# A change to a kernel

A Trainium2 kernel in raw Bass for eight cores. Each change is traced through the code before it is run; then its result is given, and at the end why.

## The inputs

From the reference program:

~~~python
D_MODEL = 1024
BATCH = 8
SEQ = 2048
DEPTH = 1
HEAD_DIM = 64
ATTN_GROUPS = ((128, 1), (512, 4), (2048, 16))
HEADS_PER_GROUP = 8
N_HEADS = HEADS_PER_GROUP * len(ATTN_GROUPS)
ATTN_WIDTH = N_HEADS * HEAD_DIM
ATTN_OUT = HEADS_PER_GROUP * HEAD_DIM
POOL_WINDOWS = (2, 4, 8, 16)
POOL_WIDTH = D_MODEL // 2
POOL_GROUP = POOL_WIDTH // len(POOL_WINDOWS)
D_FF = ((8 * D_MODEL // 3 + 255) // 256) * 256
ROPE_THETA = 10000.0
RMS_EPS = 1e-6
Q_BLOCK = 64
NEG_INF = -1e30
IN_SPLITS = (POOL_WIDTH, ATTN_WIDTH, ATTN_WIDTH, ATTN_WIDTH, D_MODEL, D_MODEL)
IN_WIDTH = sum(IN_SPLITS)
kernel_name = "hybrid_pool_dilated_attn_gated_encoder"
def setup_inputs(seed: int = 0) -> dict:
    key = jax.random.key(seed)
    ks = jax.random.split(key, 16)
    f32 = jnp.float32
    def w(k, shape, fan_in):
        return jax.random.normal(k, shape, f32) * (fan_in ** -0.5)
    def gain(k):
        return 1.0 + 0.05 * jax.random.normal(k, (DEPTH, D_MODEL), f32)
    return {
        "x": jax.random.normal(ks[0], (BATCH, SEQ, D_MODEL), f32),
        "norm_mix_pre": gain(ks[1]),
        "w_in": w(ks[2], (DEPTH, D_MODEL, IN_WIDTH), D_MODEL),
        "w_pool_grp": w(ks[3], (DEPTH, len(POOL_WINDOWS), POOL_GROUP, POOL_GROUP), POOL_GROUP),
        "pool_scale": 1.0 + 0.1 * jax.random.normal(ks[4], (DEPTH, POOL_WIDTH), f32),
        "w_pool_br": w(ks[5], (DEPTH, POOL_WIDTH, D_MODEL), POOL_WIDTH),
        "w_attn_br": w(ks[6], (DEPTH, ATTN_OUT, D_MODEL), ATTN_OUT),
        "w_out": w(ks[7], (DEPTH, D_MODEL, D_MODEL), D_MODEL),
        "norm_mix_post": gain(ks[8]),
        "norm_ffn_pre": gain(ks[9]),
        "w_ffn_gate": w(ks[10], (DEPTH, D_MODEL, D_FF), D_MODEL),
        "w_ffn_up": w(ks[11], (DEPTH, D_MODEL, D_FF), D_MODEL),
        "w_ffn_down": w(ks[12], (DEPTH, D_FF, D_MODEL), D_FF),
        "norm_ffn_post": gain(ks[13]),
    }
~~~

## The kernel

This version passes the check below. Parts that the changes do not touch are left out, as marked.

~~~python
import numpy as np
from contextlib import ExitStack
import concourse.bass as bass
import concourse.mybir as mybir
from concourse.bass_utils import run_bass_kernel_spmd
F32 = mybir.dt.float32
BF16 = mybir.dt.bfloat16
ALU = mybir.AluOpType
AF = mybir.ActivationFunctionType
S = 2048
D = 1024
NT = 16
# ... lines 13 to 19 left out
class Tracker:
# ... lines 21 to 47 left out
    def _waits(self, eng, deps):
        need = {}
        for (s, v) in deps:
            if eng == "pe" and s == "pe":
                continue
            if s == "pe" and v > self.cnt["pe"]:
                raise AssertionError("wait on a future PE mark")
            if self.seen[eng].get(s, 0) < v:
                need[s] = max(need.get(s, 0), v)
        for s, v in need.items():
            self.seen[eng][s] = v
            sem = self.sem[s]
            self.log.append((eng, "wait", s, v))
            self.q[eng].append(lambda e, sem=sem, v=v: e.wait_ge(sem, v))
# ... lines 62 to 68 left out
    def op(self, eng, fn, reads=(), writes=(), mark=True):
# ... lines 70 to 73 left out
        if mark:
            self.cnt[eng] += 1
            sem = self.sem[eng]
            self.q[eng].append(lambda e, fn=fn, sem=sem: fn(e).then_inc(sem, 1))
# ... lines 78 to 83 left out
    def dma(self, qeng, key, fn, reads=(), writes=()):
# ... lines 85 to 89 left out
        self.q[qeng].append(lambda e, fn=fn, sem=sem: fn(e).then_inc(sem, 16))
# ... lines 91 to 95 left out
    def inherit(self, new, old):
        got = {}
        for o in old:
            t = self.lastw.get(o)
            for s, v in ([t] if t else []) + list(self.readers.get(o, {}).items()):
                got[s] = max(got.get(s, 0), v)
        for n in new:
            d = self.readers.setdefault(n, {})
            for s, v in got.items():
                d[s] = max(d.get(s, 0), v)
# ... lines 106 to 109 left out
def build_program(dbg=None, stop_after=99):
# ... lines 111 to 114 left out
    w_in = din("w_in", (D, 7168))
# ... lines 116 to 119 left out
    w_out = din("w_out", (D, D))
# ... lines 121 to 131 left out
    if dbg:
        for name, shape in dbg.items():
            dbg_out[name] = nc.dram_tensor("dbg_" + name, list(shape), F32, kind="ExternalOutput").ap()
    with ExitStack() as es:
        arena = es.enter_context(nc.sbuf_tensor("arena", [128, ARENA_WORDS], F32))
        ps = es.enter_context(nc.psum_tensor("ps", [128, 4096], F32))
        tk = Tracker(nc, es)
        _CACHE['tk'] = tk
        def f32v(off, n):
            return arena[:, off:off + n]
        def bfv(off, nwords):
            return arena[:, off:off + nwords].bitcast(BF16)
        def bank(k, n=1):
            return ps[:, k * 512:(k + n) * 512]
        def MM(out, lhsT, rhs, start=True, stop=True, reads=(), writes=(), mark=False, shared=False):
            if shared:
                tk.op("pe", lambda e: e.matmul(out, lhsT=lhsT, rhs=rhs, start=start, stop=stop, skip_group_check=True),
                      reads, writes, mark)
            else:
                tk.op("pe", lambda e: e.matmul(out, lhsT=lhsT, rhs=rhs, start=start, stop=stop), reads, writes, mark)
        def TR(out, in_, reads=(), writes=(), mark=False):
            tk.op("pe", lambda e: e.transpose(out, in_, ident), reads, writes, mark)
        def ACT(out, in_, func, reads=(), writes=(), scale=None, accum_out=None):
            kw = {}
            if scale is not None:
                kw["scale"] = scale
            if accum_out is not None:
                kw["accum_out"] = accum_out
            tk.op("act", lambda e: e.activation(out=out, in_=in_, func=func, **kw), reads, writes)
        def TT(out, in0, in1, op, reads=(), writes=(), eng="dve"):
            tk.op(eng, lambda e: e.tensor_tensor(out=out, in0=in0, in1=in1, op=op), reads, writes)
        def STT(out, in0, scalar, in1, op0, op1, reads=(), writes=()):
            tk.op("dve", lambda e: e.scalar_tensor_tensor(out=out, in0=in0, scalar=scalar, in1=in1, op0=op0, op1=op1),
                  reads, writes)
        def TS(out, in0, s1, s2, op0, op1=None, reads=(), writes=()):
# ... lines 167 to 171 left out
        def VCOPY(out, in_, reads=(), writes=()):
            tk.op("dve", lambda e: e.tensor_copy(out=out, in_=in_), reads, writes)
        def RCP(out, in_, reads=(), writes=()):
            tk.op("dve", lambda e: e.reciprocal(out=out, in_=in_), reads, writes)
        def MEMSET(out, val, reads=(), writes=()):
            tk.op("dve", lambda e: e.memset(out, val), reads, writes)
        def DMA(qeng, key, out, in_, reads=(), writes=()):
            tk.dma(qeng, key, lambda e: e.dma_start(out=out, in_=in_), reads, writes)
        dump_n = [0]
        def DUMP(name, src, res):
            if name in dbg_out:
                tk.barrier()
                dst = dbg_out[name]
                DMA("pool", "c0", dst, src, reads=res, writes=("dbg" + name,))
                tk.barrier()
        O_HT = 0
        O_C1 = 8192
        O_SM = 13312
        A = 13824
        hT = bfv(O_HT, 8192).rearrange("p (c t) -> p c t", c=8)
        smbf = bfv(O_SM, 352)
        rotR = smbf[:, 0:128]
# ... lines 194 to 198 left out
        O_V = A + 8192
        O_QK = A + 20480
        O_WR = A + 28672
        O_WV = A + 32768
        O_CS = A + 34816
        oattnT = bfv(A, 4096).rearrange("p (j t) -> p j t", j=4)
        mixedT = bfv(A + 4096, 4096).rearrange("p (g t) -> p g t", g=4)
        stat_i = [0]
        epsb = stat[:, 120:121]
        MEMSET(epsb, EPS, writes=("epsb",))
        onesf = stat[:, 56:120]
        MEMSET(onesf, 1.0, writes=("onesf",))
        ACT(stat[:, 121:122], epsb, AF.Ln, reads=("epsb",), writes=("warm",))
        ACT(stat[:, 122:123], epsb, AF.Exp, reads=("epsb",), writes=("warm",))
        def rstd_act(src_ap, src_res, junk_ap, junk_res):
            k = stat_i[0] % 14
            stat_i[0] += 1
            st = stat[:, k * 4:(k + 1) * 4]
# ... lines 217 to 229 left out
        DMA("pool", "c0", band.rearrange("p g v e t -> p (g v e t)"), c_band, writes=("C1b",))
        tk.retoken("c0", ("smbf", "C1b"))
        def late_consts():
            DMA("sp", "c2", g0, gains[0:1, :].partition_broadcast(128), writes=("C1g",))
        def late_consts2():
            DMA("sp", "c1", psc, pscale, writes=("psc",))
            DMA("sp", "c1", f32v(O_QK + 6400, 1536), c_icnt, writes=("C1i",))
            tk.retoken("c1", ("psc", "C1i"))
        DMA("pool", "w6", Wu, w_in[:, 0:512].rearrange("(c p) f -> p c f", p=128), writes=("Wu",))
        DMA("pool", "w7", wgrp, w_pgrp.rearrange("(g c) d -> c g d", c=128), writes=("wgrp",))
        wring = [bfv(O_WR + i * 512, 512).rearrange("p (c f) -> p c f", c=8) for i in range(8)]
        Wv = [bfv(O_WV + i * 1024, 1024).rearrange("p (c f) -> p c f", c=8) for i in range(2)]
        units = [(jp, g) for jp in range(4) for g in range(3)]
        def issue_qk(u):
            jp, g = units[u]
            fc = g * 4 + jp
            for m, off in enumerate((512, 2048)):
                s_ = (u % 4) * 2 + m
                DMA("pool", "w%d" % s_, wring[s_],
                    w_in[:, off + fc * 128: off + (fc + 1) * 128].rearrange("(c p) f -> p c f", p=128),
                    writes=(("wr", s_),))
        def issue_v(w):
            half, g = divmod(w, 3)
            c0 = 3584 + g * 512 + half * 256
            DMA("pool", "v%d" % (w % 2), Wv[w % 2], w_in[:, c0:c0 + 256].rearrange("(c p) f -> p c f", p=128),
                writes=(("Wv", w % 2),))
        xring = [f32v(O_V + 7168 + i * 1024, 1024) for i in range(3)]
        hbf = [bfv(O_V + 10240 + i * 512, 512) for i in range(3)]
        gb = [0]
        def gbank():
            k = gb[0] % 8
            gb[0] += 1
            return k
        def to_featmajor(i, src_bf, src_res, dstT):
            k = gbank()
            pb = bank(k).bitcast(BF16).rearrange("p (c t) -> p c t", c=8)
            for c in range(8):
                TR(pb[:, c, :], src_bf[:, c * 128:(c + 1) * 128], reads=src_res + ("smbf",), writes=(("ps", k),),
                   mark=(c == 7))
            ACT(dstT[:, :, i * 128:(i + 1) * 128], pb, AF.Copy, reads=(("ps", k),), writes=(("hT", i),))
        u_tok = bfv(A, 4096).rearrange("p (i f) -> p i f", i=16)
        p1st = {}
        def p1_s1(i):
            sl = i % 3
            DMA("sp", "x%d" % sl, xring[sl], x[i * 128:(i + 1) * 128, :], writes=(("xr", sl),))
            hb = hbf[i % 3]
            p1st[i] = rstd_act(xring[sl], (("xr", sl),), hb, (("hbf", i % 3),))
        def p1_s2(i):
            sl = i % 3
            hb = hbf[i % 3]
            rs, rr = p1st.pop(i)
            STT(hb, xring[sl], rs, g0, ALU.mult, ALU.mult, reads=(("xr", sl), rr, "C1g"), writes=(("hbf", i % 3),))
        def p1_s3(i):
# ... lines 283 to 285 left out
            for c in range(8):
                TR(pb[:, c, :], hb[:, c * 128:(c + 1) * 128], reads=(("hbf", i % 3), "smbf"), writes=(("ps", k),),
                   mark=(c == 7))
        def p1_s4(i):
            k = i % 4
            pb = bank(k).bitcast(BF16).rearrange("p (c t) -> p c t", c=8)
            if i % 2 == 0:
                ACT(hT[:, :, i * 128:(i + 1) * 128], pb, AF.Copy, reads=(("ps", k),), writes=(("hT", i),))
            else:
                VCOPY(hT[:, :, i * 128:(i + 1) * 128], pb, reads=(("ps", k),), writes=(("hT", i),))
        def p1_s5(i):
            k = 4 + i % 4
            for c in range(8):
                MM(bank(k), hT[:, c, i * 128:(i + 1) * 128], Wu[:, c, :], start=(c == 0), stop=(c == 7),
                   reads=(("hT", i), "Wu"), writes=(("ps", k),), mark=(c == 7))
# ... lines 301 to 303 left out
        for t in range(NT + 5):
            for stg, fn in enumerate((p1_s1, p1_s2, p1_s3, p1_s4, p1_s5, p1_s6)):
# ... lines 306 to 311 left out
        HT_ALL = tuple(("hT", i) for i in range(NT))
        DUMP("hT", hT[:, 0, :], HT_ALL)
        def _rest():
            grpT = bfv(O_V + 3072, 4096).rearrange("p (g t) -> p g t", g=4)
            masks = bfv(O_C1, 1280)
            qs = [bfv(O_C1 + 1280 + i * 256, 256) for i in range(3)]
            den = [f32v(O_C1 + 2048 + i * 512, 512) for i in range(2)]
            PT = [bfv(O_C1 + 3072 + i * 256, 256) for i in range(6)]
            cosT = f32v(O_CS, 2048)
            sinT = f32v(O_CS + 2048, 2048)
            QT = [bfv(O_QK + s_ * 2048, 1024) for s_ in range(4)]
            KT = [bfv(O_QK + s_ * 2048 + 1024, 1024) for s_ in range(4)]
            Vf = [bfv(O_V + s_ * 3072, 3072) for s_ in range(4)]
            Vn = [v_.rearrange("p (n j x) -> p n j x", n=NT, j=2) for v_ in Vf]
            issue_qk(0)
            issue_v(0)
            tk.inherit(("C1m", ("qs", 0), ("qs", 1), ("qs", 2)), ("C1g",))
            DMA("pool", "c4", f32v(O_CS, 4096), c_cs, writes=("cs",))
            DMA("pool", "c0", masks, c_mask, writes=("C1m",))
            issue_v(1)
            for u in range(1, 4):
                issue_qk(u)
            def vones(s_):
                tk.op("pool", lambda e, o_=Vn[s_][:, :, :, 64:128]: e.memset(o_, 1.0), (), (("Vone", s_),))
            vones(0)
            pbanks = [[6, 7, 2, 3, 4, 5]]
# ... lines 338 to 418 stand in the diff
                    i = 4 * tb + j
                    var = 0 if i == 0 else (2 if i == NT - 1 else 1)
                    es_ = [e for e in (-1, 0, 1) if 0 <= i + e < NT]
                    for n_, e in enumerate(es_):
                        MM(bank(k)[:, j * 128:(j + 1) * 128], u_tok[:, i + e, g * 128:(g + 1) * 128],
                           band[:, g, var, e + 1, :], start=(n_ == 0), stop=(n_ == len(es_) - 1),
                           reads=(("u", i + e), "C1b"), writes=(("ps", k),), mark=(j == 3 and n_ == len(es_) - 1))
                inv = 1.0 / (2 * POOL_R[g] + 1)
                j0, j1 = {0: (1, 4), 3: (0, 3)}.get(tb, (0, 4))
                i0_ = 4 * tb + j0
                i1_ = 4 * tb + j1
                tk.op("act", lambda e, o_=grpT[:, g, i0_ * 128:i1_ * 128], i_=bank(k)[:, j0 * 128:j1 * 128],
                      m_=inv: e.mul(out=o_, in_=i_, mul=m_),
                      (("ps", k),), tuple(("grp", g, ii) for ii in range(i0_, i1_)))
                for j in range(4):
                    i = 4 * tb + j
                    if i not in (0, NT - 1):
                        continue
                    var = 0 if i == 0 else 2
                    TT(grpT[:, g, i * 128:(i + 1) * 128], bank(k)[:, j * 128:(j + 1) * 128], icnt[:, g, var, :], ALU.mult,
                       reads=(("ps", k), "C1i"), writes=(("grp", g, i),))
            def pool_grp(g, tb):
                k = pool_bank()
                MM(bank(k), wgrp[:, g, :], grpT[:, g, tb * 512:(tb + 1) * 512],
                   reads=tuple(("grp", g, 4 * tb + j) for j in range(4)) + ("wgrp",), writes=(("ps", k),), mark=True)
                TS(mixedT[:, g, tb * 512:(tb + 1) * 512], bank(k), psc[:, g:g + 1], None, ALU.mult,
                   reads=(("ps", k), "psc"), writes=(("mixT", g, tb),))
            pl_i = [0]
            def pool_bank():
                k = pl_i[0] % 2
                pl_i[0] += 1
                return k
            pq = [(g, tb) for g in range(4) for tb in range(4)]
            pro = w_steps(0) + u_steps(0)
# ... lines 453 to 461 stand in the diff
            p1_old = (tuple(("grp", g, i) for g in range(4) for i in range(NT)) + tuple(("xr", i) for i in range(3)) +
                      tuple(("hbf", i) for i in range(3)))
            c_old = ("Wu", "C1b", "C1i", "wgrp")
            tk.inherit(tuple(("PT", i) for i in range(6)), ("C1g",))
            tk.inherit(tuple(("Vone", s_) for s_ in (1, 2, 3)), p1_old)
            tk.inherit(tuple(("QK", s_, m, tb) for s_ in (1, 2, 3) for m in range(2) for tb in range(4)), c_old)
# ... lines 468 to 474 stand in the diff
                return min(max(32 * (n % 4) - 16, 0), 64)
            groups = []
            for jp in range(4):
                for hh in range(2):
                    for g in range(3):
                        gt = 4 if g == 2 else 2
                        for b in range(NT // gt):
                            groups.append((jp, hh, g, list(range(b * gt, (b + 1) * gt))))
            NG = len(groups)
            sc_i = [0]
            pt_i = [0]
            live = {}
            def emit_S(i):
# ... lines 488 to 498 stand in the diff
                    if g == 0:
                        a0 = qwin(0, n)
                        r_ = Qv[pr, :, :, a0:a0 + 16]
                        o_ = o_.rearrange("p (c b a) -> p c b a", c=4, b=4)
                    elif g == 1:
                        a0 = qwin(1, n)
                        r_ = Qv[pr, n // 4, :, a0:a0 + 64]
                        o_ = o_.rearrange("p (b a) -> p b a", b=4)
                    else:
                        r_ = Qv[pr, n // 4, n % 4, :]
# ... lines 509 to 514 stand in the diff
                    m0 = 2048
                else:
                    nt = NT if g == 0 else 4
                    m0 = g * 1024 + (0 if tl[0] % nt == 0 else (512 if tl[-1] % nt == nt - 1 else 256))
                TT(PT[p_], PT[p_], masks[:, m0:m0 + 512], ALU.mult, reads=(("PT", p_), "C1m"), writes=(("PT", p_),))
            dn_i = [0]
            def emit_norm(jp, hh, c):
                orow = slice(64 * hh, 64 * hh + 64)
                drow = slice(64 - 64 * hh, 128 - 64 * hh)
                d_ = dn_i[0] % 2
                dn_i[0] += 1
                ACT(den[d_][orow, :], bank(c)[drow, :], AF.Ln, reads=(("ps", c),), writes=(("den", d_),))
                ACT(den[d_][orow, :], den[d_][orow, :], AF.Exp, reads=(("den", d_),), writes=(("den", d_),), scale=-1.0)
                TT(oattnT[orow, jp, :].rearrange("p (a b c) -> p c b a", b=4, c=4)[:, c, :, :],
                   bank(c)[orow, :].rearrange("p (b a) -> p b a", b=4),
                   den[d_][orow, :].rearrange("p (b a) -> p b a", b=4), ALU.mult,
                   reads=(("ps", c), ("den", d_)), writes=(("oat", jp, hh),))
            def emit_PV(i):
                jp, hh, g, tl = groups[i]
                w = (jp // 2) * 3 + g
                s_ = w % 4
                p_ = live.pop(i)
                W = 512 // len(tl)
                for m, n in enumerate(tl):
                    lh = Vf[s_][:, (n * 2 + jp % 2) * 192 + hh * 64:(n * 2 + jp % 2) * 192 + hh * 64 + 128]
                    rd = (("PT", p_), ("V", s_, n // 2), ("Vone", s_))
                    lastm = (m == len(tl) - 1)
                    if g == 0:
                        a0 = qwin(0, n)
                        for c in range(4):
                            MM(bank(c).rearrange("p (b a) -> p b a", b=4)[:, :, a0:a0 + 16], lh,
                               PT[p_][:, m * W + c * 64:m * W + (c + 1) * 64].rearrange("p (b a) -> p b a", b=4),
                               start=(n == 0), stop=False, reads=rd, writes=(("ps", c),), mark=(lastm and c == 3), shared=True)
                    elif g == 1:
                        a0 = qwin(1, n)
                        c = n // 4
                        MM(bank(c).rearrange("p (b a) -> p b a", b=4)[:, :, a0:a0 + 64], lh,
                           PT[p_][:, m * W:(m + 1) * W].rearrange("p (b a) -> p b a", b=4),
                           start=False, stop=False, reads=rd, writes=(("ps", c),), mark=lastm, shared=True)
                    else:
                        c = n // 4
                        MM(bank(c)[:, (n % 4) * 128:(n % 4 + 1) * 128], lh, PT[p_][:, m * W:(m + 1) * W],
                           start=False, stop=lastm, reads=rd, writes=(("ps", c),), mark=lastm, shared=True)
                if g == 2:
                    emit_norm(jp, hh, tl[0] // 4)
            jobs = []
            def add(steps, rel, due):
                for n_, s_ in enumerate(steps):
                    jobs.append([rel, due, len(jobs), s_])
            add(w_steps(1), 0, 6)
            add(u_steps(1), 0, 5)
            add(w_steps(2), 0, 14)
            add(u_steps(2), 0, 13)
            for u in range(3, 12):
                jp, g = units[u]
                free = (jp - 1) * 40 + {0: -1, 1: 28, 2: 36}[g]
                add(u_steps(u), max(free, 0), jp * 40 + 8 * g - 3)
# ... lines 572 to 664 stand in the diff
            xring2 = [f32v(A + i * 1024, 1024) for i in range(3)]
            tileA = [f32v(A + 3072 + i * 1024, 1024) for i in range(2)]
            tileB = [f32v(A + 22528 + i * 1024, 1024) for i in range(4)]
            hbf2 = [bfv(A + 5120 + i * 512, 512) for i in range(3)]
            g1 = f32v(O_C1, 1024)
            g2 = f32v(O_C1 + 1024, 1024)
            g3 = f32v(O_C1 + 2048, 1024)
            h2T = hT
            big_i = [0]
            tl_i = [0]
            p4 = {}
            def p4_s1(i):
                sl = i % 3
                DMA("sp", "x%d" % sl, xring2[sl], x[i * 128:(i + 1) * 128, :], writes=(("xr", sl),))
                kb = (i % 3) * 2
                for half in range(2):
                    for c in range(8):
                        MM(bank(kb + half), msumT[:, c, i * 128:(i + 1) * 128], Wout[:, c, half * 512:(half + 1) * 512],
                           start=(c == 0), stop=(c == 7), reads=(("ms", c, i // 4), "Wout"),
                           writes=(("ps", kb + half),), mark=(c == 7))
# ... lines 685 to 688 left out
            def p4_s2(i):
                d_ = p4[i]
                kb, ta, tb_, sl = d_["kb"], d_["ta"], d_["tb"], d_["sl"]
                pres = (("ps", kb), ("ps", kb + 1))
                STT(tileA[ta], bank(kb, 2), d_["rs"], g1, ALU.mult, ALU.mult, reads=pres + (d_["rr"], ("C1g", 0)),
                    writes=(("tA", ta),))
                TT(tileB[tb_], tileA[ta], xring2[sl], ALU.add, reads=(("tA", ta), ("xr", sl)), writes=(("tB", tb_),))
                DMA("sp", "ys%d" % (i % 4), y[i * 128:(i + 1) * 128, :], tileB[tb_], reads=(("tB", tb_),),
                    writes=(("y", i),))
            def p4_s3(i):
                d_ = p4[i]
                tb_ = d_["tb"]
                hb = hbf2[i % 3]
                d_["rs2"], d_["rr2"] = rstd_act(tileB[tb_], (("tB", tb_),), hb, (("hbf", i % 3),))
            def p4_s4(i):
                d_ = p4[i]
                tb_ = d_["tb"]
                hb = hbf2[i % 3]
                STT(hb, tileB[tb_], d_["rs2"], g2, ALU.mult, ALU.mult, reads=(("tB", tb_), d_["rr2"], ("C1g", 1)),
                    writes=(("hbf", i % 3),))
            def p4_s5(i):
# ... lines 710 to 712 left out
                for c in range(8):
                    TR(pb[:, c, :], hb[:, c * 128:(c + 1) * 128], reads=(("hbf", i % 3), "smbf"), writes=(("ps", k),),
                       mark=(c == 7))
            def p4_s6(i):
                p4.pop(i)
                k = 6 + i % 2
                pb = bank(k).bitcast(BF16).rearrange("p (c t) -> p c t", c=8)
                if i % 4 == 3:
                    VCOPY(h2T[:, :, i * 128:(i + 1) * 128], pb, reads=(("ps", k),), writes=(("hT", i),))
                else:
                    ACT(h2T[:, :, i * 128:(i + 1) * 128], pb, AF.Copy, reads=(("ps", k),), writes=(("hT", i),))
            for t in range(NT + 5):
                for stg, fn in enumerate((p4_s1, p4_s2, p4_s3, p4_s4, p4_s5, p4_s6)):
# ... lines 726 to 728 left out
            for f in range(2):
                for i_, wsrc in enumerate((w_fg, w_fu)):
                    DMA("pool", "w%d" % (2 * f + i_), fpre[2 * f + i_],
                        wsrc[:, f * 128:(f + 1) * 128].rearrange("(c p) f -> p c f", p=128),
                        writes=(("fr", 6 + 2 * f + i_),))
            DUMP("h2T", h2T[:, 0, :], HT_ALL)
            yield
# ... lines 736 to 742 left out
            for f in range(NF):
                if f == 2:
                    DMA("pool", "w7", Wd, w_fd.rearrange("(f p) d -> p f d", p=128), writes=("Wd",))
                fsl = []
                for i_, wsrc in enumerate((w_fg, w_fu)):
                    if f < 2:
                        fsl.append(6 + 2 * f + i_)
                        continue
                    s_ = fs_i[0] % 6
                    fs_i[0] += 1
                    DMA("pool", "w%d" % s_, fring[s_],
                        wsrc[:, f * 128:(f + 1) * 128].rearrange("(c p) f -> p c f", p=128), writes=(("fr", s_),))
                    fsl.append(s_)
                for tb in range(4):
                    tsl = slice(tb * 512, (tb + 1) * 512)
                    kA, kB = gbank(), gbank()
                    for kk, s_ in ((kA, fsl[0]), (kB, fsl[1])):
                        for c in range(8):
                            MM(bank(kk), fring[s_][:, c, :], h2T[:, c, tsl], start=(c == 0), stop=(c == 7),
                               reads=(("fr", s_),) + HT_ALL[4 * tb:4 * tb + 4], writes=(("ps", kk),), mark=(c == 7))
                    s0 = sr_i[0] % 2
                    sr_i[0] += 1
                    ACT(sring[s0], bank(kA), AF.Silu, reads=(("ps", kA),), writes=(("sr", s0),))
                    TT(hidT[:, f, tsl], bank(kB), sring[s0], ALU.mult, reads=(("ps", kB), ("sr", s0)), writes=(("hid", f, tb),))
            DUMP("hidT", hidT[:, 0, :], tuple(("hid", 0, tb) for tb in range(4)))
            yield
# ... lines 769 to 785 left out
            def p5_s2(i):
                d_ = p5.pop(i)
# ... lines 788 to 811 left out
        def _(e):
# ... lines 813 to 815 left out
        def _(e):
# ... lines 817 to 819 left out
        def _(e):
# ... lines 821 to 823 left out
        def _(e):
# ... lines 825 to 827 left out
        def _(e):
# ... lines 829 to 831 left out
def _constants():
# ... lines 833 to 849 left out
    i_ = np.arange(128)[:, None]
# ... lines 851 to 885 left out
def make_in_maps(inputs, n_cores=8):
    f = lambda a: np.ascontiguousarray(np.asarray(a, dtype=np.float32))
    consts = _constants()
    shared = dict(
        w_in=f(inputs["w_in"][0]),
# ... lines 891 to 894 left out
        w_out=f(inputs["w_out"][0]),
# ... lines 896 to 902 left out
        shared[k_] = f(v_)
# ... lines 904 to 910 left out
def kernel(**inputs):
    nc = _get_nc()
    in_maps = make_in_maps(inputs, 8)
    res = run_bass_kernel_spmd(nc, in_maps, core_ids=list(range(8)))
    out = np.stack([np.asarray(r["y"], dtype=np.float32) for r in res.results], axis=0)
    return out
~~~

## The check

Each version is built for the chip and then run in the instruction-level simulator with its race detector on. The run must end, and the outputs must be finite and agree with the reference within bounds. A version can fail by a data race, a semaphore race, a deadlock, NaN or inf, wrong values, a read of memory that it has not written, or a refusal by the build. The simulator fills memory that was never written with NaN and refuses most reads of bytes that still belong to an earlier tile. The race detector takes semaphore waits and drains, with what follows from them, as order. Queue order serves between TensorE's matmuls and transposes, except in the row-tile case below; on another engine it does not order a compute instruction's write after an earlier compute instruction's read, whatever the distance. It also counts as data races, when nothing orders them, two engines on one PSUM bank and 32-partition quadrant, reads included; two matmuls from different row tiles of one tiling mode into one bank and quadrant; and two Pool instructions in which different Q7 cores both read or both write the same 16 partitions, the cores being counted from each operand's start partition. A wait on an engine's compute instruction covers its earlier compute instructions. Most reads of SBUF or PSUM bytes last written under another tensor's name are refused, padding included.

## Change 1, to the kernel above

~~~diff
--- before.py
+++ after.py
@@ -338,81 +338,107 @@
             pb_i = [0]
             qs_i = [0]
             pendR = []
+            gring = wring
+            def issue_gates(dc):
+                for i_, off in enumerate((5120, 6144)):
+                    s_ = (2 * dc + i_) % 8
+                    DMA("pool", "w%d" % s_, gring[s_],
+                        w_in[:, off + dc * 128: off + (dc + 1) * 128].rearrange("(c p) f -> p c f", p=128),
+                        writes=(("wr", s_),))
+            clock = [0.0]
+            def flush_R(lag=0.0):
+                while pendR and pendR[0][5] + lag <= clock[0]:
+                    k, q_, dst, res, src, _ = pendR.pop(0)
+                    MM(bank(k), rotR, qs[q_], start=False, stop=True, reads=(("qs", q_), "smbf"), writes=(("ps", k),),
+                       mark=True, shared=True)
+                    ACT(dst, src, AF.Copy, reads=(("ps", k),), writes=(res,))
             def pbank():
                 k = pbanks[0][pb_i[0] % len(pbanks[0])]
                 pb_i[0] += 1
+                while any(p_[0] == k for p_ in pendR):
+                    clock[0] = max(clock[0], pendR[0][5])
+                    flush_R()
                 return k
-            def flush_R():
-                while pendR:
-                    k, q_, dst, res, src = pendR.pop(0)
-                    MM(bank(k), rotR, qs[q_], start=False, stop=True, reads=(("qs", q_), "smbf"), writes=(("ps", k),),
-                       mark=True, shared=True)
-                    ACT(dst, src, AF.Copy, reads=(("ps", k),), writes=(res,))
-            def qk_step(u, m, tb):
+            def qk_step(u, m, tb, after=None):
                 jp, g = units[u]
                 slot = u % 4
                 buf = (QT, KT)[m][slot]
-                def f():
-                    k = pbank()
-                    s_ = slot * 2 + m
-                    for c in range(8):
-                        MM(bank(k), wring[s_][:, c, :], hT[:, c, tb * 512:(tb + 1) * 512], start=(c == 0), stop=(c == 7),
-                           reads=(("wr", s_),) + HT_ALL[4 * tb:4 * tb + 4], writes=(("ps", k),), mark=(c == 7))
-                    if pendR:
-                        flush_R()
-                    q_ = qs_i[0] % 3
-                    qs_i[0] += 1
-                    tsl = slice(tb * 512, (tb + 1) * 512)
-                    TT(qs[q_], bank(k), sinT[:, tsl], ALU.mult, reads=(("ps", k), "cs"), writes=(("qs", q_),))
-                    TT(bank(k), bank(k), cosT[:, tsl], ALU.mult, reads=("cs",), writes=(("ps", k),))
-                    if m == 1 and g == 0:
-                        dst, src = buf[:, tsl], bank(k)
-                    elif m == 1 and g == 1:
-                        dst = buf.rearrange("p (c l) -> p c l", c=4)[:, :, tb * 128:(tb + 1) * 128]
-                        src = bank(k).rearrange("p (l c) -> p c l", c=4)
+                k = pbank()
+                s_ = slot * 2 + m
+                for c in range(8):
+                    MM(bank(k), wring[s_][:, c, :], hT[:, c, tb * 512:(tb + 1) * 512], start=(c == 0), stop=(c == 7),
+                       reads=(("wr", s_),) + HT_ALL[4 * tb:4 * tb + 4], writes=(("ps", k),), mark=(c == 7))
+                    if c < 7:
+                        yield 1.0
+                q_ = qs_i[0] % 3
+                qs_i[0] += 1
+                tsl = slice(tb * 512, (tb + 1) * 512)
+                TT(qs[q_], bank(k), sinT[:, tsl], ALU.mult, reads=(("ps", k), "cs"), writes=(("qs", q_),))
+                TT(bank(k), bank(k), cosT[:, tsl], ALU.mult, reads=("cs",), writes=(("ps", k),))
+                if m == 1 and g == 0:
+                    dst, src = buf[:, tsl], bank(k)
+                elif m == 1 and g == 1:
+                    dst = buf.rearrange("p (c l) -> p c l", c=4)[:, :, tb * 128:(tb + 1) * 128]
+                    src = bank(k).rearrange("p (l c) -> p c l", c=4)
+                else:
+                    dst = buf.rearrange("p (c b a) -> p c b a", c=4, b=4)[:, :, :, tb * 32:(tb + 1) * 32]
+                    src = bank(k).rearrange("p (a b c) -> p c b a", b=4, c=4)
+                pendR.append((k, q_, dst, ("QK", slot, m, tb), src, clock[0]))
+                if m == 1 and tb == 3:
+                    if u + 4 < 12:
+                        issue_qk(u + 4)
                     else:
-                        dst = buf.rearrange("p (c b a) -> p c b a", c=4, b=4)[:, :, :, tb * 32:(tb + 1) * 32]
-                        src = bank(k).rearrange("p (a b c) -> p c b a", b=4, c=4)
-                    pendR.append((k, q_, dst, ("QK", slot, m, tb), src))
-                return f
+                        issue_gates(u - 8)
+                yield 1.0
             def v_step(w, n2):
                 half, g = divmod(w, 3)
                 s_ = w % 4
-                def f():
-                    k = pbank()
-                    for n in (2 * n2, 2 * n2 + 1):
-                        for c in range(8):
-                            hc = hT[:, c, :]
-                            if g == 0:
-                                lh = hc[:, n * 128:(n + 1) * 128]
-                                hr = HT_ALL[n:n + 1]
-                            elif g == 1:
-                                lh = hc.rearrange("p (l c) -> p c l", c=4)[:, n // 4, (n % 4) * 128:(n % 4 + 1) * 128]
-                                hr = HT_ALL[(n % 4) * 4:(n % 4) * 4 + 4]
-                            else:
-                                lh = hc.rearrange("p (a b c) -> p c b a", b=4, c=4)[:, n // 4, n % 4, :]
-                                hr = HT_ALL
-                            MM(bank(k)[:, (n % 2) * 256:(n % 2 + 1) * 256], lh, Wv[w % 2][:, c, :], start=(c == 0),
-                               stop=(c == 7), reads=(("Wv", w % 2),) + hr, writes=(("ps", k),),
-                               mark=(c == 7 and n % 2 == 1), shared=True)
-                    flush_R()
-                    ACT(Vf[s_].rearrange("p (q a x) -> p q a x", a=3, x=64)[:, n2 * 4:n2 * 4 + 4, 0:3:2, :],
-                        bank(k).rearrange("p (q a x) -> p q a x", a=2, x=64), AF.Copy, reads=(("ps", k), ("Vone", s_)),
-                        writes=(("V", s_, n2),))
-                    if w + 2 < 6 and n2 == 7:
-                        issue_v(w + 2)
-                return f
+                k = pbank()
+                for n in (2 * n2, 2 * n2 + 1):
+                    for c in range(8):
+                        hc = hT[:, c, :]
+                        if g == 0:
+                            lh = hc[:, n * 128:(n + 1) * 128]
+                            hr = HT_ALL[n:n + 1]
+                        elif g == 1:
+                            lh = hc.rearrange("p (l c) -> p c l", c=4)[:, n // 4, (n % 4) * 128:(n % 4 + 1) * 128]
+                            hr = HT_ALL[(n % 4) * 4:(n % 4) * 4 + 4]
+                        else:
+                            lh = hc.rearrange("p (a b c) -> p c b a", b=4, c=4)[:, n // 4, n % 4, :]
+                            hr = HT_ALL
+                        MM(bank(k)[:, (n % 2) * 256:(n % 2 + 1) * 256], lh, Wv[w % 2][:, c, :], start=(c == 0),
+                           stop=(c == 7), reads=(("Wv", w % 2),) + hr, writes=(("ps", k),),
+                           mark=(c == 7 and n % 2 == 1), shared=True)
+                        if c < 7 or n % 2 == 0:
+                            yield 0.5
+                ACT(Vf[s_].rearrange("p (q a x) -> p q a x", a=3, x=64)[:, n2 * 4:n2 * 4 + 4, 0:3:2, :],
+                    bank(k).rearrange("p (q a x) -> p q a x", a=2, x=64), AF.Copy, reads=(("ps", k), ("Vone", s_)),
+                    writes=(("V", s_, n2),))
+                if w + 2 < 6 and n2 == 7:
+                    issue_v(w + 2)
+                yield 0.5
             def u_steps(u):
-                st = [qk_step(u, m, tb) for m in range(2) for tb in range(4)]
-                if u + 4 < 12:
-                    last = st[-1]
-                    def g_():
-                        last()
-                        issue_qk(u + 4)
-                    st[-1] = g_
-                return st
+                return [lambda m=m, tb=tb: qk_step(u, m, tb) for m in range(2) for tb in range(4)]
             def w_steps(w):
-                return [v_step(w, n2) for n2 in range(8)]
+                return [lambda n2=n2: v_step(w, n2) for n2 in range(8)]
+            HOLD = {0: 2, 1: 1}
+            RLAG = 11.0
+            cur = [None]
+            def run(units_, source):
+                goal = clock[0] + units_
+                while clock[0] < goal:
+                    if cur[0] is None:
+                        nx = source()
+                        if nx is None:
+                            return False
+                        cur[0] = nx()
+                    d_ = next(cur[0], None)
+                    if d_ is None:
+                        cur[0] = None
+                        continue
+                    clock[0] += d_
+                    flush_R(RLAG)
+                return True
             def pool_band(g, tb):
                 k = pool_bank()
                 for j in range(4):
@@ -453,9 +479,11 @@
             for i in range(18):
                 if i < 16:
                     pool_band(*pq[i])
-                    pro[i]()
+                    run(8.0, lambda: pro.pop(0) if pro else None)
                 if i >= 2:
                     pool_grp(*pq[i - 2])
+            run(1000.0, lambda: pro.pop(0) if pro else None)
+            clock[0] += 100.0
             flush_R()
             MIX_ALL = tuple(("mixT", g, tb) for g in range(4) for tb in range(4))
             u_old = tuple(("u", i) for i in range(NT))
@@ -468,7 +496,8 @@
             tk.inherit(tuple(("oat", j, hh) for j in range(4) for hh in range(2)), u_old)
             for s_ in (1, 2, 3):
                 vones(s_)
-            pbanks[0] = [6, 7]
+            pbanks[0] = [5, 6, 7]
+            sbanks = [4]
             def qwin(g, n):
                 if g == 0:
                     return min(max(8 * n - 4, 0), 112)
@@ -488,11 +517,12 @@
                 jp, hh, g, tl = groups[i]
                 slot = (jp * 3 + g) % 4
                 pr = slice(hh * 64, (hh + 1) * 64)
-                k = 4 + sc_i[0] % 2
+                k = sbanks[sc_i[0] % len(sbanks)]
                 sc_i[0] += 1
                 W = 512 // len(tl)
                 qk = tuple(("QK", slot, m, tb) for m in range(2) for tb in range(4))
-                assert not any(p_[3] in qk for p_ in pendR)
+                if any(p_[3] in qk for p_ in pendR):
+                    flush_R(-1000.0)
                 Qv = QT[slot].rearrange("p (c b a) -> p c b a", c=4, b=4)
                 for m, n in enumerate(tl):
                     o_ = bank(k)[:, m * W:(m + 1) * W]
@@ -509,6 +539,7 @@
                     MM(o_, KT[slot][pr, n * 128:(n + 1) * 128], r_, reads=qk, writes=(("ps", k),), mark=(m == len(tl) - 1))
                 p_ = pt_i[0] % 6
                 pt_i[0] += 1
+                assert p_ not in live.values()
                 live[i] = p_
                 ACT(PT[p_], bank(k), AF.Exp, reads=(("ps", k),), writes=(("PT", p_),), scale=0.125)
                 if g == 2:
@@ -572,93 +603,126 @@
             add(w_steps(3), 0, 78)
             add(w_steps(4), 69, 87)
             add(w_steps(5), 77, 95)
-            nj = len(jobs) - 32
-            plan = {i: [] for i in range(NG)}
+            def pick(i):
+                av = [j_ for j_ in todo if j_[0] <= i]
+                if not av:
+                    return None
+                todo.remove(av[0])
+                return av[0][3]
+            NSG = 14
+            sg = [f32v(O_CS + i * 512, 512) for i in range(8)] + [f32v(O_V + 6144 + i * 512, 512) for i in range(6)]
+            raw = set()
+            gseq = [(dc, tb, i_) for dc in range(8) for tb in range(4) for i_ in range(2)]
+            g_done = [0]
+            def g_step(n, act):
+                dc, tb, i_ = gseq[n]
+                s_ = (2 * dc + i_) % 8
+                if n == 0:
+                    assert all(j_[1] == 1000 for j_ in todo)
+                    tk.inherit(tuple(("sg", q_) for q_ in range(8)), ("cs",))
+                    tk.inherit(tuple(("sg", q_) for q_ in range(8, NSG)), tuple(("V", 2, n2) for n2 in range(8)))
+                k = pbank()
+                for c in range(8):
+                    MM(bank(k), gring[s_][:, c, :], hT[:, c, tb * 512:(tb + 1) * 512], start=(c == 0), stop=(c == 7),
+                       reads=(("wr", s_),) + HT_ALL[4 * tb:4 * tb + 4], writes=(("ps", k),), mark=(c == 7))
+                    if c < 7:
+                        yield 1.0
+                if not act:
+                    raw.add(n)
+                ACT(sg[n % NSG], bank(k), AF.Sigmoid if act else AF.Copy, reads=(("ps", k),), writes=(("sg", n % NSG),))
+                g_done[0] = n + 1
+                yield 1.0
+            G0 = 124
+            for n in range(NSG):
+                jobs.append([G0, 1000, len(jobs), lambda n=n: g_step(n, False)])
             todo = sorted(jobs, key=lambda j_: (j_[1], j_[2]))
-            credit = 0.0
-            for i in range(NG):
-                rate = 2.3 if i < 14 else nj / 118.0
-                credit = min(credit + rate, 3.0)
-                while True:
-                    av = [j_ for j_ in todo if j_[0] <= i]
-                    if not av or not (credit >= 1.0 or av[0][1] <= i):
-                        break
-                    todo.remove(av[0])
-                    plan[i].append(av[0][3])
-                    credit -= 1.0
-            assert not todo
+            rels = sorted(set(j_[0] for j_ in jobs))
+            def pace(i):
+                if i < 14:
+                    return 18.4
+                best = 1e9
+                if i >= NG:
+                    return 2.0
+                for r in [r_ for r_ in rels if r_ > i] + [NG]:
+                    best = min(best, 8.0 * sum(1 for j_ in todo if j_[0] < r) / (r - i))
+                return max(best, 2.0)
             Wpb = bfv(O_WV, 2048).rearrange("p (g d) -> p g d", g=4)
             Wab = bfv(O_QK, 2048).rearrange("p (j d) -> p j d", j=4)
-            gring = wring
-            def issue_gates(dc):
-                for i_, off in enumerate((5120, 6144)):
-                    s_ = (2 * dc + i_) % 8
-                    DMA("pool", "w%d" % s_, gring[s_],
-                        w_in[:, off + dc * 128: off + (dc + 1) * 128].rearrange("(c p) f -> p c f", p=128),
-                        writes=(("wr", s_),))
+            pv_at = {}
+            for i in range(NG):
+                extra = HOLD.get(i % 20, 0) if i >= 20 else 0
+                pv_at.setdefault(min(i + 1 + extra, NG), []).append(i)
             emit_S(0)
             for i in range(NG + 1):
-                if i + 1 < NG:
+                if i + 1 < NG and len(sbanks) > 1:
                     emit_S(i + 1)
-                steps = plan.get(i, ())
-                for f_ in steps:
-                    f_()
-                if not steps:
+                goal = clock[0] + pace(i)
+                while clock[0] < goal or (todo and todo[0][1] < i):
+                    if not run(min(1.0, max(goal - clock[0], 0.5)), lambda: pick(i)):
+                        break
+                if cur[0] is None and not todo:
+                    clock[0] = goal + 10.0
                     flush_R()
-                if i >= 1:
-                    emit_PV(i - 1)
+                    sbanks = [4, 5, 6]
+                if i + 1 < NG and (len(sbanks) == 1 or i + 1 not in live):
+                    emit_S(i + 1)
+                for q_ in pv_at.get(i, ()):
+                    emit_PV(q_)
                 if i == 122:
                     tk.inherit(("Wpb",), (("Wv", 0), ("Wv", 1)))
                     DMA("pool", "w8", Wpb, w_pbr.rearrange("(g c) d -> c g d", c=128), writes=("Wpb",))
                     tk.inherit(("Wab",), tuple(("QK", 0, m, tb) for m in range(2) for tb in range(4)))
                     DMA("pool", "w9", Wab, w_abr.rearrange("(j p) d -> p j d", p=128), writes=("Wab",))
-                if i == 137:
-                    for dc in range(4):
-                        issue_gates(dc)
             DUMP("oattnT", oattnT[0:64, 0, :], (("oat", 0, 0),))
             yield
             msumT = bfv(O_V, 8192).rearrange("p (c t) -> p c t", c=8)
             Wout = bfv(O_V + 8192, 4096).rearrange("p (c d) -> p c d", c=8)
-            sg = [f32v(O_CS + i * 512, 512) for i in range(4)]
-            tt_ = [f32v(O_CS + 2048 + i * 512, 512) for i in range(4)]
+            tt_ = [f32v(O_QK + 2048 + i * 512, 512) for i in range(4)]
             v_old = tuple(("V", s_, n2) for s_ in range(4) for n2 in range(8)) + tuple(("Vone", s_) for s_ in range(4))
             tk.inherit(tuple(("ms", dc, tb) for dc in range(8) for tb in range(4)) + ("Wout",), v_old)
-            tk.inherit(tuple((nm, i) for nm in ("sg", "tt") for i in range(4)), ("cs",))
+            tk.inherit(tuple(("ms", dc, tb) for dc in (6, 7) for tb in range(4)), tuple(("sg", n) for n in range(8, NSG)))
+            tk.inherit(tuple(("tt", i) for i in range(4)), tuple(("QK", 1, m, tb) for m in range(2) for tb in range(4)))
             tk.inherit(tuple(("C1g", j) for j in range(3)),
                        ("C1m",) + tuple(("qs", i) for i in range(3)) + tuple(("den", i) for i in range(2)) +
                        tuple(("PT", i) for i in range(6)))
             for j in range(3):
                 DMA("sp", "c1", f32v(O_C1 + j * 1024, 1024), gains[j + 1:j + 2, :].partition_broadcast(128), writes=(("C1g", j),))
             tk.retoken("c1", tuple(("C1g", j) for j in range(3)))
-            sg_i = [0]
-            for dc in range(8):
-                if dc == 1:
-                    DMA("pool", "w10", Wout, w_out.rearrange("(c p) d -> p c d", p=128), writes=("Wout",))
-                if dc >= 1 and dc + 3 < 8:
-                    issue_gates(dc + 3)
-                gsl = ((2 * dc) % 8, (2 * dc + 1) % 8)
-                for tb in range(4):
-                    tsl = slice(tb * 512, (tb + 1) * 512)
-                    kA, kB, kC, kD = gbank(), gbank(), gbank(), gbank()
-                    for kk, s_ in ((kC, gsl[0]), (kD, gsl[1])):
-                        for c in range(8):
-                            MM(bank(kk), gring[s_][:, c, :], hT[:, c, tsl], start=(c == 0), stop=(c == 7),
-                               reads=(("wr", s_),) + HT_ALL[4 * tb:4 * tb + 4], writes=(("ps", kk),), mark=(c == 7))
-                    for j in range(4):
-                        MM(bank(kB), Wab[:, j, dc * 128:(dc + 1) * 128], oattnT[:, j, tsl], start=(j == 0),
-                           stop=(j == 3), reads=("Wab", ("oat", j, 0), ("oat", j, 1)), writes=(("ps", kB),),
-                           mark=(j == 3))
-                    for g in range(4):
-                        MM(bank(kA), Wpb[:, g, dc * 128:(dc + 1) * 128], mixedT[:, g, tsl], start=(g == 0), stop=(g == 3),
-                           reads=("Wpb", ("mixT", g, tb)), writes=(("ps", kA),), mark=(g == 3))
-                    s0 = sg_i[0] % 4
-                    s1 = (sg_i[0] + 1) % 4
-                    sg_i[0] += 2
-                    ACT(sg[s0], bank(kC), AF.Sigmoid, reads=(("ps", kC),), writes=(("sg", s0),))
-                    ACT(sg[s1], bank(kD), AF.Sigmoid, reads=(("ps", kD),), writes=(("sg", s1),))
-                    TT(tt_[s0], bank(kA), sg[s0], ALU.mult, reads=(("ps", kA), ("sg", s0)), writes=(("tt", s0),))
-                    TT(tt_[s1], bank(kB), sg[s1], ALU.mult, reads=(("ps", kB), ("sg", s1)), writes=(("tt", s1),))
-                    TT(msumT[:, dc, tsl], tt_[s0], tt_[s1], ALU.add, reads=(("tt", s0), ("tt", s1)), writes=(("ms", dc, tb),))
+            pbanks[0] = [4, 5, 6, 7]
+            ab_i = [0]
+            LOOK = 4
+            clock[0] += 100.0
+            while cur[0] is not None:
+                run(8.0, lambda: None)
+            for idx in range(32):
+                dc, tb = divmod(idx, 4)
+                if tb == 0:
+                    if dc == 1:
+                        DMA("pool", "w10", Wout, w_out.rearrange("(c p) d -> p c d", p=128), writes=("Wout",))
+                    if dc >= 1 and dc + 3 < 8:
+                        issue_gates(dc + 3)
+                tsl = slice(tb * 512, (tb + 1) * 512)
+                while g_done[0] < min(2 * idx + 2 + LOOK, 64):
+                    for _ in g_step(g_done[0], True):
+                        pass
+                kA, kB = [2 * (ab_i[0] % 2), 2 * (ab_i[0] % 2) + 1]
+                ab_i[0] += 1
+                for j in range(4):
+                    MM(bank(kB), Wab[:, j, dc * 128:(dc + 1) * 128], oattnT[:, j, tsl], start=(j == 0),
+                       stop=(j == 3), reads=("Wab", ("oat", j, 0), ("oat", j, 1)), writes=(("ps", kB),),
+                       mark=(j == 3))
+                for g in range(4):
+                    MM(bank(kA), Wpb[:, g, dc * 128:(dc + 1) * 128], mixedT[:, g, tsl], start=(g == 0), stop=(g == 3),
+                       reads=("Wpb", ("mixT", g, tb)), writes=(("ps", kA),), mark=(g == 3))
+                for o_, kk in ((0, kA), (1, kB)):
+                    n = 2 * idx + o_
+                    s_ = n % NSG
+                    t_ = n % 4
+                    if n in raw:
+                        ACT(sg[s_], sg[s_], AF.Sigmoid, reads=(("sg", s_),), writes=(("sg", s_),))
+                    TT(tt_[t_], bank(kk), sg[s_], ALU.mult, reads=(("ps", kk), ("sg", s_)), writes=(("tt", t_),))
+                TT(msumT[:, dc, tsl], tt_[(2 * idx) % 4], tt_[(2 * idx + 1) % 4], ALU.add,
+                   reads=(("tt", (2 * idx) % 4), ("tt", (2 * idx + 1) % 4)), writes=(("ms", dc, tb),))
             DUMP("msumT", msumT[:, 0, :], tuple(("ms", 0, tb) for tb in range(4)))
             yield
             tk.barrier()
~~~

### Trace

1. Inventory, in diff order.
 - Hunk 1: gate weights get `issue_gates`, reusing `wring`; a `clock`, lagged `flush_R` and new `pbank` appear; `qk_step`/`v_step` become generators; `HOLD`, `RLAG`, `run` are new.
 - Hunk 2: the prologue goes through `run(8.0, ...)`, then a drain of 1000.
 - Hunk 3: `pbanks` becomes [5,6,7], `sbanks` [4].
 - Hunks 4 and 5: `emit_S` takes its bank from `sbanks`, flushes pending rotations, and asserts on PT slots.
 - Hunk 6: `g_step` with a 14-slot `sg` ring, `pace`, `pv_at`; `tt_` moves to O_QK+2048; the gate phase uses banks 4-7 and 0-3; the `sg`/`tt` inherits are rewritten; `Wout` is still loaded at `dc == 1`.

2. `qs` has three slots, and the rotation matmul is now emitted late. Can a `qs` slot be overwritten first? A step lasts 8 units (8 × 1.0, or 16 × 0.5). An entry appended at t is flushed at t+11, and the next appends come at about t+8 and t+16. At most two are pending, so three slots suffice. A pending bank cannot be reused: `while any(p_[0] == k for p_ in pendR)` flushes it.

3. Interleaved generators leave unmarked matmuls open while S or PV matmuls are emitted. The assertion on a future PE mark could matter. The readers of `("ps", k)` in `qk_step`, `v_step` and `g_step` are emitted only after the c == 7 matmul with its mark. Any intervening S mark is later on PE, and a wait on it covers the earlier instructions. This closes.

4. Are Q and K ready before S? Unit 1 has due 5, w1 6, u2 13, w2 14. With 18.4 units per trip the running totals 64, 128, 192 and 256 are reached at i = 3, 6, 10 and 13. S(8) is emitted at i = 7 and S(16) at i = 15. At i = 14 the pace is the smallest over releases; up to r = 68 it is 39 jobs × 8 / 54, about 5.8. Unit 3 (due 37) therefore finishes near i = 23. Copies that are still pending are forced by `flush_R(-1000.0)`.

5. Slot reuse in QK: u4 is released at 28 and takes slot 0, whose last S is group 27, emitted in trip 26. u9 is released at 79 and takes slot 1, with last S 79 emitted in trip 78. V slot 0: w4 is released at 69; PV(67) is in trip 68, since 67 % 20 = 7 has no hold. These orders hold and the tracker sees the names.

6. `HOLD` puts PV 20, 21 and 22 all in trip 23, in order. S(24) is emitted before them, so five of groups 20 to 24 are live in a ring of six. `assert p_ not in live.values()` does not fire.

7. Gate weights: u = 8..11 call `issue_gates(0..3)`, slots 0,1 to 6,7, each just after that unit's last matmul. `("wr", s_)` carries the readers. At i = 122 Wab takes QK slot 0, whose last S is group 119, and Wpb takes the Wv slots, finished with w5. Both inherit the right names.

8. When `todo` is empty, `sbanks = [4, 5, 6]`. S(i+1) is emitted at the top of later trips, and `i + 1 not in live` stops a second emission. Banks 5 and 6 have no open projection then. This closes.

9. `sg` addresses: slots 0-7 are O_CS..O_CS+4095, exactly `cs`, and inherit it after every rotation multiply is emitted. Slots 8-13 are `f32v(O_V + 6144 + i * 512, 512)`, i = 0..5, so O_V+6144..O_V+9215. That is V slot 2 (2 × 3072 = 6144), used by w2 only, last PV 79. The start of the ring is safe: `tk.inherit(... range(8, NSG) ... ("V", 2, n2))`. `tt_` is O_QK+2048..4095, QK slot 1, inherited.

10. What else lies at O_V+8192..9215? `Wout = bfv(O_V + 8192, 4096)` covers O_V+8192..12287; chunk c = 0 is words 8192..8703, chunk c = 1 is 8704..9215. These are `sg[12]` and `sg[13]`, byte for byte. Which name joins them? ("Wout",) inherits only `v_old`, the V and Vone names. The added inherit from ("sg", 8..13) names only ("ms", 6 and 7, tb). No line links "Wout" with ("sg", 12) or ("sg", 13).

11. Timing of that pair. At idx = 4 (dc 1, tb 0) the Pool queue gets the Wout DMA, waiting at most for the last PV matmuls through V slot 1. Gates n = 12, 13 are consumed at idx = 6: in the raw case `ACT(sg[s_], sg[s_], AF.Sigmoid, reads=(("sg", s_),)...)`, then `TT(tt_[t_], bank(kk), sg[s_], ...)`. If they were not raw, the ACT write from PSUM takes their place. Neither ACT nor DVE waits on "Wout", and the DMA waits on neither. The ring comes back at n = 26, 27, 40, 41, 54 and 55, each an ACT write into Wout's first two chunks, those of n = 26 and 27 with no wait that covers the DMA. The DMA is free to run beside those of n = 26 and 27. This is an unordered write against reads and writes, on every schedule the code gives.

12. The second overlap: msumT chunk dc = 6 is O_V+6144..7167, i.e. sg 8 and 9; dc = 7 is sg 10 and 11. The inherit for dc 6, 7 is taken before the late gates exist. At idx 24, `g_done` must reach 54, so n = 50 (50 % 14 = 8) has been emitted to sg[8]. The DVE write of msumT[6, tb 0] lands in words 6144..6399 of that slot without depending on it, and idx 25 then reads sg[8]. That is another missing order, with damaged values behind it.

13. Values would also be wrong: chunks 0 and 1 of Wout would hold fp32 gate bits read as bf16. The race is met earlier, around idx 4 to 6, before Wout is first read in p4_s1.

14. Weighing: the scheduling, PSUM and slot changes of steps 2 to 8 hold. The first fault to be met is the Wout DMA over sg 12 and 13, certain because no wait joins the names; the msumT overlap comes later and wrong values follow both. The race detector is expected to report a data race in SBUF.

Verdict before the run: it fails with a data race (chance of passing: 4 in 100).

### Result

The version failed with a data race.

~~~text
RaceCondition: Single-core race (core 0)
WRITE(arena) without proper synchronization with prior op WRITE(arena) which is Activation instruction #452, but this WRITE is only synchronized with Activation instructions through #449. The current op is SDMA packets on SWDGE queue 0 (qPoolDynamic) engines 0,1,2,3,4,5,6,7,8,9,10,11,12,13,14,15 (#46 on engine 0).
Prior Instruction I-8558 : ACT Activation out=[dt.float32@arena_set+30720:[[52900, 128], [1, 512]]] in=[dt.float32@ps_set+3072:[[4096, 128], [1, 512]], 0, 1, 0] func=ActivationFunctionType.Copy  update:S[act]++1
Current Instruction I-11369 :  PL DMACopy out=[dt.bfloat16@arena_set+60416:[[105800, 128], [1024, 8], [1, 1024]]] in=[dt.float32@w_out_set:[[1024, 128], [131072, 8], [1, 1024]]] queue=qPoolDynamic mode=Copy oob_is_err=True cce_op=AluOpType.bypass single_packet=False ant_dge_precooked=False  update:S[w10]+=16
~~~

## Trying a fix

Steps 10 and 11 found it: word 30720 is `sg[13]`, written by Activation #452, and bf16 offset 60416 is word 30208, `Wout`; the wait reaches only #449. Late gates must leave slots 8 to 13, and `Wout` and step 12's `msumT` chunks must inherit their last users.

~~~diff
--- before.py
+++ after.py
@@ -611,4 +611,6 @@
                 return av[0][3]
             NSG = 14
+            def sg_slot(n):
+                return n if n < NSG else n % 8
             sg = [f32v(O_CS + i * 512, 512) for i in range(8)] + [f32v(O_V + 6144 + i * 512, 512) for i in range(6)]
             raw = set()
@@ -630,5 +632,6 @@
                 if not act:
                     raw.add(n)
-                ACT(sg[n % NSG], bank(k), AF.Sigmoid if act else AF.Copy, reads=(("ps", k),), writes=(("sg", n % NSG),))
+                q_ = sg_slot(n)
+                ACT(sg[q_], bank(k), AF.Sigmoid if act else AF.Copy, reads=(("ps", k),), writes=(("sg", q_),))
                 g_done[0] = n + 1
                 yield 1.0
@@ -681,5 +684,4 @@
             v_old = tuple(("V", s_, n2) for s_ in range(4) for n2 in range(8)) + tuple(("Vone", s_) for s_ in range(4))
             tk.inherit(tuple(("ms", dc, tb) for dc in range(8) for tb in range(4)) + ("Wout",), v_old)
-            tk.inherit(tuple(("ms", dc, tb) for dc in (6, 7) for tb in range(4)), tuple(("sg", n) for n in range(8, NSG)))
             tk.inherit(tuple(("tt", i) for i in range(4)), tuple(("QK", 1, m, tb) for m in range(2) for tb in range(4)))
             tk.inherit(tuple(("C1g", j) for j in range(3)),
@@ -698,5 +700,8 @@
                 dc, tb = divmod(idx, 4)
                 if tb == 0:
-                    if dc == 1:
+                    if dc == 2:
+                        tk.inherit(tuple(("ms", c_, t_) for c_ in (6, 7) for t_ in range(4)),
+                                   tuple(("sg", q_) for q_ in range(8, 12)))
+                        tk.inherit(("Wout",), (("sg", 12), ("sg", 13)))
                         DMA("pool", "w10", Wout, w_out.rearrange("(c p) d -> p c d", p=128), writes=("Wout",))
                     if dc >= 1 and dc + 3 < 8:
@@ -717,5 +722,5 @@
                 for o_, kk in ((0, kA), (1, kB)):
                     n = 2 * idx + o_
-                    s_ = n % NSG
+                    s_ = sg_slot(n)
                     t_ = n % 4
                     if n in raw:
~~~

Gates 8 to 13 are consumed by idx 6, before the inherits at idx 8, so the DMA and chunks 6 and 7 wait for the last uses. Gates from 14 on keep to eight `cs` slots; at most six gates are live with `LOOK = 4`, and gate n follows the use of n - 8. The later DMA waits on nothing behind it in the Pool queue. The main risk is a second fault in the rescheduled attention that the first hid. Chance of passing: 86 in 100.

The patched version passed the check.

The run confirms that the race is gone and that the values agree; the patched version was not run on a chip. The patch cures the fault by a real wait of the `Wout` DMA for the last uses of slots 12 and 13, and by keeping gates from 14 on out of those words. It gives up the early `Wout` load, now at idx 8 instead of 4, and six slots for late gates. "At most six gates are live" holds from idx 4 on: at idx 0 gates 0 to 13 are. No run tested the `msumT` inherit alone.

## Why change 1 failed

`Tracker` orders by resource name, not by address, so two names over the same words are ordered where an `inherit` joins them, at a `tk.barrier()`, or by chance through other waits. `inherit` copies the marks held at the moment of the call, so it has to stand after the old name's last use. Before the change the four `sg` slots lay in the `cs` words, apart from `Wout` and `msumT`, and inheriting `v_old` was enough.

A chip could be harmed (not run). The first chunks could land on gates still needed at idx 6, and n = 26, 27 and later could overwrite the weights. The Trainium skill's DMA page says that a DMA's data is known to have landed only once its semaphore has its full increment, and that waits before a DMA are made on the issuing sequencer. In the failing version the DMA waits for no use of gates 12 and 13, and the gate writes of n = 26 and 27 do not wait for the DMA.

The trace in hindsight. Step 10 decided it, by laying `sg[12]` and `sg[13]` over the first two `Wout` chunks with no inherit between them. Step 11 named the later Sigmoid and ring writes; the reported pair is the earlier raw Copy of n = 13 against the same DMA, so the cause is the same and the partner differs. Step 12's second fault, n = 50 in slot 8 under `msumT` chunk 6, was not tested, since the run stopped at the first race. The patched version removes it: `sg_slot(50)` is 50 % 8 = 2, and the inherit for chunks 6 and 7 now follows the last use of slots 8 to 11. Step 3 rests partly on left-out Tracker lines.

To carry over. When a change places a new ring in memory that a later buffer also covers, and ordering goes by resource name, map both to word ranges. Check that the later buffer's first access is ordered after the ring's last use of those words, by an `inherit` taken after that use and before that access or by another wait that covers it.
